# Forget-gate cumulative sum moved to split float32r matmuls over a table rounded in place

A Trainium2 kernel in raw Bass, reviewed for correctness before it was run.

## The reference

~~~python
import jax, jax.numpy as jnp
from jax import lax
import numpy as np
D_MODEL = 1024
BATCH = 1
SEQ = 512
DEPTH = 1
D_PLE = 256
HEAD_DIM = 64
ROPE_DIM = HEAD_DIM // 4
ROPE_THETA = 500000.0
N_HEADS_A = 8
N_HEADS_B = 8
WIDTH_A = N_HEADS_A * HEAD_DIM
WIDTH_B = N_HEADS_B * HEAD_DIM
N_IDX_HEADS = 8
IDX_DIM = 64
TOPK_MAX = 256
Q_BLOCK = 128
EPS = 1e-6
NEG = -1e30
SPLITS = (WIDTH_A, HEAD_DIM, HEAD_DIM, WIDTH_A,
          N_IDX_HEADS * IDX_DIM, IDX_DIM, N_IDX_HEADS,
          WIDTH_B, WIDTH_B, WIDTH_B, N_HEADS_B, WIDTH_B)
D_IN = sum(SPLITS)
def _offsets():
    offs, acc = [], 0
    for w in SPLITS[:-1]:
        acc += w
        offs.append(acc)
    return offs
def rmsnorm(x, g):
    xf = x.astype(jnp.float32)
    y = xf * lax.rsqrt(jnp.mean(xf * xf, axis=-1, keepdims=True) + EPS) * g.astype(jnp.float32)
    return y.astype(x.dtype)
def partial_rope(x, pos):
    half = ROPE_DIM // 2
    freqs = ROPE_THETA ** (-jnp.arange(half, dtype=jnp.float32) / half)
    ang = pos.astype(jnp.float32)[:, None] * freqs[None, :]
    cos = jnp.cos(ang)[None, :, None, :]
    sin = jnp.sin(ang)[None, :, None, :]
    x1 = x[..., :half].astype(jnp.float32)
    x2 = x[..., half:ROPE_DIM].astype(jnp.float32)
    rot = jnp.concatenate([x1 * cos - x2 * sin, x2 * cos + x1 * sin], axis=-1).astype(x.dtype)
    return jnp.concatenate([rot, x[..., ROPE_DIM:]], axis=-1)
def to_blocks(t):
    B, S = t.shape[:2]
    t = t.reshape((B, S // Q_BLOCK, Q_BLOCK) + t.shape[2:])
    return jnp.moveaxis(t, 1, 0)
def from_blocks(t):
    t = jnp.moveaxis(t, 0, 1)
    return t.reshape((t.shape[0], t.shape[1] * t.shape[2]) + t.shape[3:])
def dsa_branch(qa, ka, va, qi, ki, wi):
    B, S = ka.shape[:2]
    topk = min(TOPK_MAX, S // 4)
    nb = S // Q_BLOCK
    key_pos = jnp.arange(S)
    scale = HEAD_DIM ** -0.5
    def block(args):
        blk, q_blk, qi_blk, wi_blk = args
        q_pos = blk * Q_BLOCK + jnp.arange(Q_BLOCK)
        causal = key_pos[None, :] <= q_pos[:, None]
        dots = jnp.einsum('bqhd,bsd->bqhs', qi_blk, ki)
        score = jnp.einsum('bqhs,bqh->bqs', jax.nn.relu(dots).astype(jnp.float32),
                           wi_blk.astype(jnp.float32))
        score = jnp.where(causal[None], score, -jnp.inf)
        _, sel = lax.top_k(score, topk)
        k_sel = jax.vmap(lambda k, i: k[i])(ka, sel)
        v_sel = jax.vmap(lambda v, i: v[i])(va, sel)
        logits = jnp.einsum('bqhd,bqkd->bhqk', q_blk, k_sel).astype(jnp.float32) * scale
        valid = sel <= q_pos[None, :, None]
        logits = jnp.where(valid[:, None], logits, NEG)
        probs = jax.nn.softmax(logits, axis=-1).astype(v_sel.dtype)
        return jnp.einsum('bhqk,bqkd->bqhd', probs, v_sel)
    out = lax.map(block, (jnp.arange(nb), to_blocks(qa), to_blocks(qi), to_blocks(wi)))
    return from_blocks(out)
def fox_branch(qb, kb, vb, log_f):
    B, S = qb.shape[:2]
    nb = S // Q_BLOCK
    key_pos = jnp.arange(S)
    scale = HEAD_DIM ** -0.5
    c = jnp.cumsum(log_f, axis=1)
    c_k = jnp.transpose(c, (0, 2, 1))
    def block(args):
        blk, q_blk, cq_blk = args
        q_pos = blk * Q_BLOCK + jnp.arange(Q_BLOCK)
        causal = key_pos[None, :] <= q_pos[:, None]
        logits = jnp.einsum('bqhd,bshd->bhqs', q_blk, kb).astype(jnp.float32) * scale
        logits = logits + jnp.transpose(cq_blk, (0, 2, 1))[..., None] - c_k[:, :, None, :]
        logits = jnp.where(causal[None, None], logits, NEG)
        probs = jax.nn.softmax(logits, axis=-1).astype(vb.dtype)
        return jnp.einsum('bhqs,bshd->bqhd', probs, vb)
    out = lax.map(block, (jnp.arange(nb), to_blocks(qb), to_blocks(c)))
    return from_blocks(out)
def first_inputs(seed: int = 0) -> dict:
    key = jax.random.key(seed)
    ks = jax.random.split(key, 14)
    f32 = jnp.float32
    nrm = lambda k, shape, fan_in: jax.random.normal(k, shape, f32) * (fan_in ** -0.5)
    x = jax.random.normal(ks[0], (BATCH, SEQ, D_MODEL), f32)
    p = jax.random.normal(ks[1], (DEPTH, BATCH, SEQ, D_PLE), f32)
    w_in = nrm(ks[2], (DEPTH, D_MODEL, D_IN), D_MODEL)
    b_forget = jax.random.uniform(ks[3], (DEPTH, N_HEADS_B), f32, 1.0, 5.0)
    w_branch_a = nrm(ks[4], (DEPTH, WIDTH_A, D_MODEL), WIDTH_A)
    w_branch_b = nrm(ks[5], (DEPTH, WIDTH_B, D_MODEL), WIDTH_B)
    w_merge = nrm(ks[6], (DEPTH, D_MODEL, 2 * D_MODEL), D_MODEL)
    w_out = nrm(ks[7], (DEPTH, D_MODEL, D_MODEL), D_MODEL)
    g_pre = 1.0 + 0.02 * jax.random.normal(ks[8], (DEPTH, D_MODEL), f32)
    g_post = 1.0 + 0.02 * jax.random.normal(ks[9], (DEPTH, D_MODEL), f32)
    w_ple = nrm(ks[10], (DEPTH, D_PLE, D_MODEL), D_PLE)
    w_ple_gate = nrm(ks[11], (DEPTH, D_MODEL, D_MODEL), D_MODEL)
    g_ple = 1.0 + 0.02 * jax.random.normal(ks[12], (DEPTH, D_MODEL), f32)
    return {"x": x, "p": p, "w_in": w_in, "b_forget": b_forget,
            "w_branch_a": w_branch_a, "w_branch_b": w_branch_b, "w_merge": w_merge,
            "w_out": w_out, "g_pre": g_pre, "g_post": g_post, "w_ple": w_ple,
            "w_ple_gate": w_ple_gate, "g_ple": g_ple}
def first_block(x, p, w_in, b_forget, w_branch_a, w_branch_b, w_merge, w_out,
              g_pre, g_post, w_ple, w_ple_gate, g_ple):
    B, S, _ = x.shape
    pos = jnp.arange(S)
    offs = _offsets()
    idx_scale = (N_IDX_HEADS ** -0.5) * (IDX_DIM ** -0.5)
    for i in range(DEPTH):
        h = rmsnorm(x, g_pre[i])
        proj = h @ w_in[i]
        (qa, ka, va, gate_a, qi, ki, wi, qb, kb, vb, fb, gate_b) = jnp.split(proj, offs, axis=-1)
        qa = partial_rope(qa.reshape(B, S, N_HEADS_A, HEAD_DIM), pos)
        ka = partial_rope(ka.reshape(B, S, 1, HEAD_DIM), pos).reshape(B, S, HEAD_DIM)
        qi = partial_rope(qi.reshape(B, S, N_IDX_HEADS, IDX_DIM), pos)
        ki = partial_rope(ki.reshape(B, S, 1, IDX_DIM), pos).reshape(B, S, IDX_DIM)
        wi = wi * idx_scale
        att_a = dsa_branch(qa, ka, va, qi, ki, wi).reshape(B, S, WIDTH_A)
        y_a = (att_a * jax.nn.silu(gate_a)) @ w_branch_a[i]
        log_f = jax.nn.log_sigmoid(fb.astype(jnp.float32) + b_forget[i].astype(jnp.float32))
        att_b = fox_branch(qb.reshape(B, S, N_HEADS_B, HEAD_DIM),
                           kb.reshape(B, S, N_HEADS_B, HEAD_DIM),
                           vb.reshape(B, S, N_HEADS_B, HEAD_DIM), log_f).reshape(B, S, WIDTH_B)
        y_b = (att_b * jax.nn.silu(gate_b)) @ w_branch_b[i]
        m_a, m_b = jnp.split(jax.nn.sigmoid(h @ w_merge[i]), 2, axis=-1)
        out = (m_a * y_a + m_b * y_b) @ w_out[i]
        x = x + rmsnorm(out, g_post[i])
        e = p[i] @ w_ple[i]
        gate = jax.nn.sigmoid(x @ w_ple_gate[i])
        x = x + rmsnorm(gate * e, g_ple[i])
    return x
ROPE_THETA_2 = 10000.0
BLOCK = 128
SWA_HEADS = 8
SWA_KV_HEADS = 2
SWA_GROUP = SWA_HEADS // SWA_KV_HEADS
WINDOW = 128
MLA_HEADS = 8
MLA_NOPE_DIM = 64
MLA_ROPE_DIM = 32
MLA_V_DIM = 64
MLA_QK_DIM = MLA_NOPE_DIM + MLA_ROPE_DIM
Q_LORA_RANK = 384
KV_LORA_RANK = 256
D_FF = -(-8 * D_MODEL // (3 * 256)) * 256
IN_SIZES = [
    SWA_HEADS * HEAD_DIM,
    SWA_KV_HEADS * HEAD_DIM,
    SWA_KV_HEADS * HEAD_DIM,
    Q_LORA_RANK,
    KV_LORA_RANK,
    MLA_ROPE_DIM,
    D_MODEL,
    D_MODEL,
]
IN_WIDTH = int(sum(IN_SIZES))
IN_OFFSETS = [int(v) for v in np.cumsum(IN_SIZES)[:-1]]
def rmsnorm_2(x, g):
    xf = x.astype(jnp.float32)
    xf = xf * lax.rsqrt(jnp.mean(xf * xf, axis=-1, keepdims=True) + EPS)
    return (xf * g.astype(jnp.float32)).astype(x.dtype)
def rope_tables(seq, dim):
    inv = ROPE_THETA_2 ** (-jnp.arange(0, dim, 2, dtype=jnp.float32) / dim)
    ang = jnp.arange(seq, dtype=jnp.float32)[:, None] * inv[None, :]
    return jnp.cos(ang)[:, None, :], jnp.sin(ang)[:, None, :]
def apply_rope(x, cos, sin):
    xf = x.astype(jnp.float32)
    x1, x2 = jnp.split(xf, 2, axis=-1)
    out = jnp.concatenate([x1 * cos - x2 * sin, x2 * cos + x1 * sin], axis=-1)
    return out.astype(x.dtype)
def swa_sink_attention(q, k, v, sinks):
    B, S = q.shape[0], q.shape[1]
    nb = S // BLOCK
    qb = q.reshape(B, nb, BLOCK, SWA_KV_HEADS, SWA_GROUP, HEAD_DIM)
    def band(t):
        tp = jnp.pad(t, ((0, 0), (BLOCK, 0), (0, 0), (0, 0)))
        tb = tp.reshape(B, nb + 1, BLOCK, SWA_KV_HEADS, HEAD_DIM)
        return jnp.concatenate([tb[:, :-1], tb[:, 1:]], axis=2)
    kw, vw = band(k), band(v)
    s = jnp.einsum('bnqhgd,bnkhd->bnhgqk', qb, kw,
                   preferred_element_type=jnp.float32) * (HEAD_DIM ** -0.5)
    qi = jnp.arange(BLOCK)[:, None]
    kj = jnp.arange(2 * BLOCK)[None, :]
    diff = qi - kj + BLOCK
    band_ok = (diff >= 0) & (diff < WINDOW)
    kpos = jnp.arange(nb)[:, None] * BLOCK + kj - BLOCK
    mask = band_ok[None] & (kpos >= 0)[:, None, :]
    s = jnp.where(mask[None, :, None, None], s, -jnp.inf)
    sink = sinks.astype(jnp.float32).reshape(1, 1, SWA_KV_HEADS, SWA_GROUP, 1, 1)
    m = jnp.maximum(jnp.max(s, axis=-1, keepdims=True), sink)
    p = jnp.exp(s - m)
    denom = jnp.sum(p, axis=-1, keepdims=True) + jnp.exp(sink - m)
    p = (p / denom).astype(v.dtype)
    o = jnp.einsum('bnhgqk,bnkhd->bnqhgd', p, vw)
    return o.reshape(B, S, SWA_HEADS * HEAD_DIM)
def mla_attention(q_nope, q_rope, k_nope, k_rope, v):
    B, S = q_nope.shape[0], q_nope.shape[1]
    nb = S // BLOCK
    scale = MLA_QK_DIM ** -0.5
    kpos = jnp.arange(S)
    def to_blocks(t):
        return jnp.moveaxis(t.reshape(B, nb, BLOCK, *t.shape[2:]), 1, 0)
    def one_block(args):
        qn, qr, n = args
        s = (jnp.einsum('bqhd,bkhd->bhqk', qn, k_nope, preferred_element_type=jnp.float32)
             + jnp.einsum('bqhr,bkr->bhqk', qr, k_rope, preferred_element_type=jnp.float32)) * scale
        qpos = n * BLOCK + jnp.arange(BLOCK)
        causal = kpos[None, :] <= qpos[:, None]
        s = jnp.where(causal[None, None], s, -jnp.inf)
        p = jax.nn.softmax(s, axis=-1).astype(v.dtype)
        return jnp.einsum('bhqk,bkhd->bqhd', p, v)
    o = lax.map(one_block, (to_blocks(q_nope), to_blocks(q_rope), jnp.arange(nb)))
    return jnp.moveaxis(o, 0, 1).reshape(B, S, MLA_HEADS * MLA_V_DIM)
def second_inputs(seed: int = 0) -> dict:
    key = jax.random.key(seed)
    ks = jax.random.split(key, 17)
    f32 = jnp.float32
    def w(k, shape, fan_in):
        return jax.random.normal(k, shape, f32) * (fan_in ** -0.5)
    def gain(k, shape):
        return 1.0 + 0.02 * jax.random.normal(k, shape, f32)
    L = DEPTH
    return {
        "x": jax.random.normal(ks[0], (BATCH, SEQ, D_MODEL), f32),
        "mix_norm_g": gain(ks[1], (L, D_MODEL)),
        "w_in": w(ks[2], (L, D_MODEL, IN_WIDTH), D_MODEL),
        "swa_sinks": 0.5 * jax.random.normal(ks[3], (L, SWA_HEADS), f32),
        "q_norm_g": gain(ks[4], (L, Q_LORA_RANK)),
        "w_uq": w(ks[5], (L, Q_LORA_RANK, MLA_HEADS * MLA_QK_DIM), Q_LORA_RANK),
        "kv_norm_g": gain(ks[6], (L, KV_LORA_RANK)),
        "w_ukv": w(ks[7], (L, KV_LORA_RANK, MLA_HEADS * (MLA_NOPE_DIM + MLA_V_DIM)), KV_LORA_RANK),
        "w_o_swa": w(ks[8], (L, SWA_HEADS * HEAD_DIM, D_MODEL), SWA_HEADS * HEAD_DIM),
        "w_o_mla": w(ks[9], (L, MLA_HEADS * MLA_V_DIM, D_MODEL), MLA_HEADS * MLA_V_DIM),
        "w_out": w(ks[10], (L, D_MODEL, D_MODEL), D_MODEL),
        "ffn_norm_g": gain(ks[11], (L, D_MODEL)),
        "w_gate": w(ks[12], (L, D_MODEL, D_FF), D_MODEL),
        "w_up": w(ks[13], (L, D_MODEL, D_FF), D_MODEL),
        "w_down": w(ks[14], (L, D_FF, D_MODEL), D_FF),
        "final_norm_g": gain(ks[15], (D_MODEL,)),
    }
def second_block(x, mix_norm_g, w_in, swa_sinks, q_norm_g, w_uq, kv_norm_g, w_ukv,
              w_o_swa, w_o_mla, w_out, ffn_norm_g, w_gate, w_up, w_down, final_norm_g):
    B, S = x.shape[0], x.shape[1]
    cos_a, sin_a = rope_tables(S, HEAD_DIM)
    cos_b, sin_b = rope_tables(S, MLA_ROPE_DIM)
    for l in range(DEPTH):
        h = rmsnorm_2(x, mix_norm_g[l])
        proj = h @ w_in[l]
        qa, ka, va, q_lat, kv_lat, k_r, g_a, g_b = jnp.split(proj, IN_OFFSETS, axis=-1)
        qa = apply_rope(qa.reshape(B, S, SWA_HEADS, HEAD_DIM), cos_a, sin_a)
        ka = apply_rope(ka.reshape(B, S, SWA_KV_HEADS, HEAD_DIM), cos_a, sin_a)
        va = va.reshape(B, S, SWA_KV_HEADS, HEAD_DIM)
        o_a = swa_sink_attention(qa, ka, va, swa_sinks[l])
        cq = rmsnorm_2(q_lat, q_norm_g[l])
        qb = (cq @ w_uq[l]).reshape(B, S, MLA_HEADS, MLA_QK_DIM)
        q_nope, q_rope = jnp.split(qb, [MLA_NOPE_DIM], axis=-1)
        q_rope = apply_rope(q_rope, cos_b, sin_b)
        ckv = rmsnorm_2(kv_lat, kv_norm_g[l])
        kvb = (ckv @ w_ukv[l]).reshape(B, S, MLA_HEADS, MLA_NOPE_DIM + MLA_V_DIM)
        k_nope, vb = jnp.split(kvb, [MLA_NOPE_DIM], axis=-1)
        k_rope = apply_rope(k_r[:, :, None, :], cos_b, sin_b)[:, :, 0, :]
        o_b = mla_attention(q_nope, q_rope, k_nope, k_rope, vb)
        y = jax.nn.sigmoid(g_a) * (o_a @ w_o_swa[l]) + jax.nn.sigmoid(g_b) * (o_b @ w_o_mla[l])
        x = x + y @ w_out[l]
        h = rmsnorm_2(x, ffn_norm_g[l])
        x = x + (jax.nn.silu(h @ w_gate[l]) * (h @ w_up[l])) @ w_down[l]
    return rmsnorm_2(x, final_norm_g)
def setup_inputs(seed=0):
    out = dict(first_inputs(seed))
    for name, value in second_inputs(seed + 1).items():
        if name != "x":
            out[name + "_2"] = value
    return out
def reference(
    x, p, w_in, b_forget, w_branch_a, w_branch_b, w_merge, w_out, g_pre, g_post, w_ple,
    w_ple_gate, g_ple, mix_norm_g_2, w_in_2, swa_sinks_2, q_norm_g_2, w_uq_2, kv_norm_g_2,
    w_ukv_2, w_o_swa_2, w_o_mla_2, w_out_2, ffn_norm_g_2, w_gate_2, w_up_2, w_down_2,
    final_norm_g_2,
):
    x = first_block(
        x, p, w_in, b_forget, w_branch_a, w_branch_b, w_merge, w_out, g_pre, g_post, w_ple,
        w_ple_gate, g_ple,
    )
    return second_block(
        x, mix_norm_g_2, w_in_2, swa_sinks_2, q_norm_g_2, w_uq_2, kv_norm_g_2, w_ukv_2,
        w_o_swa_2, w_o_mla_2, w_out_2, ffn_norm_g_2, w_gate_2, w_up_2, w_down_2, final_norm_g_2,
    )
_drawn_inputs = setup_inputs
def setup_inputs(seed=0):
    import zlib
    import numpy as np
    out = dict(_drawn_inputs(seed))
    spreads = {}
    factors = {'g_post': 4.427,
     'g_ple': 4.707,
     'mix_norm_g_2': 8.0,
     'swa_sinks_2': 182.463,
     'q_norm_g_2': 8.0,
     'kv_norm_g_2': 8.0,
     'ffn_norm_g_2': 5.708,
     'final_norm_g_2': 23.931}
    for name, (base, spread) in spreads.items():
        noise = np.random.default_rng([zlib.crc32(name.encode()), seed]).standard_normal(out[name].shape)
        drawn = base * np.exp(spread * noise) if base else spread * noise
        out[name] = __import__('jax').numpy.asarray(drawn.astype(out[name].dtype))
    for name, factor in factors.items():
        out[name] = (out[name] * factor).astype(out[name].dtype)
    return out
~~~

## The kernel before

This version passed the check below.

Parts that the change does not touch are left out, as marked.

~~~python
from contextlib import ExitStack
import numpy as np
import concourse.bass as bass
from concourse import mybir
F32 = mybir.dt.float32
F32R = mybir.dt.float32r
BF16 = mybir.dt.bfloat16
ALU = mybir.AluOpType
ACT = mybir.ActivationFunctionType
P = 128
S = 512
NB = S // P
D = 1024
KD = D // P
DH = 64
H = 8
WA = H * DH
TOPK = min(256, S // 4)
EPS = 1e-6
NEG = -1e30
TAKEN = -3e38
D_PLE = 256
QR, KVR, MR = 384, 256, 32
MQK = DH + MR
DFF = 2816
CH = 2048
O_QA, O_KA, O_GA, O_QI, O_KI = 0, 512, 640, 1152, 1664
O_QB, O_KB, O_VB, O_FB, O_GB = 1736, 2248, 2760, 3272, 3280
O2_Q, O2_KV, O2_QL, O2_KVL, O2_GA, O2_GB = 0, 512, 768, 1152, 1440, 2464
SM_W = 208
SM_KI, SM_WI, SM_FB, SM_KA, SM_VA = 0, 64, 72, 80, 144
_C = {}
# ... lines 33 to 37 left out
CST_W = _at
GV = {"pre": 0, "post": 8, "ple": 16, "mix": 24, "ffn": 32, "q": 40, "kv": 43}
GV_W = 45
X_PIECES = ((0, 1), (1, 2), (2, 4), (4, 6), (6, 8))
W_PIECES = ((0, 1), (1, 2), (2, 4), (4, 6), (6, 8))
WARM = 10
# ... lines 44 to 125 left out
CHUNKS, UNITS = plan_weights()
LAST_OF = {f + n - 1: name for name, (f, n, _, _) in UNITS.items()}
# ... lines 128 to 139 left out
ATT = {n: Attn(n, i, k) for i, (n, k) in enumerate((("fox", causal_keys), ("dsa", causal_keys),
                                                    ("swa", band_keys), ("mla", causal_keys)))}
NU = NB * H
SIDE = {"fox": ("ga", "qa"), "dsa": ("m0", "m1"), "swa": ("n0", "n1"), "mla": ("n2", "n3")}
# ... lines 144 to 147 left out
SIDE_ALL, SIDE_FROM = 32, 2
SIDE_NEXT = {"fox": 38, "dsa": 38, "swa": 36, "mla": 38}
SIDE_FIRST = {"fox": 8, "dsa": 8, "swa": 10, "mla": 16}
SIDE_TAIL = {"fox": ((29, 2),), "dsa": ((29, 2),), "swa": ((25, 1), (35, 2)), "mla": ((22, 1),)}
SIDE_HI = {"fox": (20, 27), "dsa": (20, 27), "swa": (16, 24), "mla": (11, 19)}
SIDE_LO = {"fox": ((20, 21, 22, 23), (27, 28, 29, 30)), "dsa": ((20, 21, 22, 23), (27, 28, 29, 30)),
# ... lines 154 to 161 left out
PAIR_HI_AT, PAIR_LO_AT = {6: 2, 14: 3}, {6: 2, 14: 3}
ROUNDS_KA, ROUNDS_PAIR, ROUNDS_VB, ROUNDS_NEXT = 2, 7, 1, 2
PT_W = NB * (NB + 1)
RING = 5
LAG_R, LAG_T, LAG_HI, LAG_LO, LAG_PV = 2, 4, 4, 5, 8
# ... lines 167 to 219 left out
USE = plan_banks()
def build(nc, dram, out):
    ctx = ExitStack()
    with ctx:
        def sb(name, shape, dt=F32):
            return ctx.enter_context(nc.sbuf_tensor(name, shape, dt))
        def sem(name):
            return ctx.enter_context(nc.semaphore(name))
        def place(name, offset, shape, dt=F32):
            with ExitStack() as st:
                if offset:
                    st.enter_context(nc.sbuf_tensor("below_" + name, [P, int(offset * 256)], F32))
                return st.enter_context(nc.sbuf_tensor(name, shape, dt))
        rT = sb("rT", [P, NB])
        ident = sb("ident", [P, P])
        ident16 = sb("ident16", [P, P], BF16)
        diag16 = sb("diag16", [P, P], BF16)
        ones = sb("ones", [P, P])
        gv = sb("gv", [P, GV_W])
        mx = sb("mx", [P, NU])
        nbias = sb("nbias", [P, NU])
        sums = sb("sums", [P, NU])
        rsum = sb("rsum", [P, NU])
        m8 = sb("m8", [P, 3, 8])
        snk = sb("snk", [P, 2, H])
        bfg = sb("bfg", [P, H])
        lf = sb("lf", [P, 4, NB * H])
        qs = sb("qs", [P, 2, H])
        sb("pad", [P, 104])
        w_raw = sb("w_raw", [P, 2, CH])
        w_hi = sb("w_hi", [P, 2, CH], F32R)
        w_lo = sb("w_lo", [P, 2, CH], F32R)
        aH = sb("aH", [P, KD, S], F32R)
        aL = sb("aL", [P, KD, S], F32R)
        rB = sb("rB", [P, S])
        ssum = sb("ssum", [P, S])
        sq = sb("sq", [P, 2, S])
        cst = place("cst", 106.5, [P, CST_W - P])
        xT = place("xT", 0, [P, KD, S])
        tmI = place("tmI", 16, [P, NB, S])
        spI = place("spI", 24, [P, NB, H, P], F32R)
        qiS = place("qiS", 40, [P, H, S], F32R)
        kiS = place("kiS", 56, [P, 2, S], F32R)
        kdI = place("kdI", 60, [P, 2, NB, P], F32R)
        kaS = place("kaS", 64, [P, 2, S], F32R)
        vaS = place("vaS", 68, [P, NB, 2, DH], F32R)
        sm = place("sm", 94, [P, NB, SM_W])
        rp = place("rp", 104, [P, 2, 256])
        sc = place("sc", 72, [P, 9 * P])
        sp = place("sp", 78, [P, RING, S])
        attB = place("attB", 90, [P, NB, S])
        low_rows, low_rows2 = place("low_rows", 88, [DH, S]), place("low_rows2", 60, [DH, S])
        attA = place("attA", 98, [P, NB, S])
        cT = place("cT", 102, [H, S])
        qbT, kbT = place("qbT", 0, [P, NB, S]), place("kbT", 8, [P, NB, S])
        fQ, fK = place("fQ", 16, [P, 2, S], F32R), place("fK", 20, [P, 2, 2, S], F32R)
        tQ, tK = place("tQ", 102, [P, S]), place("tK", 104, [P, S])
        oddQ, oddK = place("oddQ", 123, [P, S]), place("oddK", 125, [P, S])
        vbS = place("vbS", 28, [P, NB, H, 2, DH], F32R)
        pT = place("pT", 44, [P, 2, PT_W, P], F32R)
        cB = place("cB", 98, [P, 2, S])
        tmA = place("tmA", 0, [P, NB, S])
        qaS = place("qaS", 8, [P, H, S], F32R)
# ... lines 283 to 323 left out
        NF = DFF // P
        fH, fL = place("fH", 16, [P, NF, S], F32R), place("fL", 60, [P, NF, S], F32R)
        fg, fu = place("fg", 104, [P, 2, S]), place("fu", 108, [P, 2, S])
        gfin = place("gfin", 104, [P, D])
        xr = xT[:, :, :].rearrange("p a b -> p (a b)").rearrange("p (b d) -> p b d", b=NB)
        oT, eT = yB, yA
        def tab(name):
            o, w = _C[name]
            return cst[:, o - P:o - P + w]
        def rope_tab(name, half):
            return tab(name).rearrange("p (b f) -> p b f", b=NB)
        bank = [ctx.enter_context(nc.psum_tensor(f"bank{i}", [P, S], F32)) for i in range(8)]
        filled = [sem(f"filled{i}") for i in range(8)]
        emptied = [sem(f"emptied{i}") for i in range(8)]
        w_landed = [sem(f"w_landed{i}") for i in range(2)]
        w_hi_ready, w_lo_ready, w_used = sem("w_hi_ready"), sem("w_lo_ready"), sem("w_used")
        x_landed = [sem(f"x_landed{i}") for i in range(len(X_PIECES))]
        qi_landed = [sem(f"qi_landed{i}") for i in range(len(W_PIECES))]
        qi_hi, qi_lo = sem("qi_hi"), sem("qi_lo")
        gains_landed, cst_landed, small_landed, p_landed = sem("gains_landed"), sem("cst_landed"), sem("small_landed"), sem("p_landed")
        ones_ready, half_ready = sem("ones_ready"), sem("half_ready")
        sq_ready, sum_ready, rt_ready = sem("sq_ready"), sem("sum_ready"), sem("rt_ready")
        diag_ready = sem("diag_ready")
        a_hi_ready, a_lo_ready = sem("a_hi_ready"), sem("a_lo_ready")
        roped, kr_copied = sem("roped"), sem("kr_copied")
        logf_ready, cum_stored = sem("logf_ready"), sem("cum_stored")
        cum_landed = [sem(f"cum_landed{i}") for i in range(2)]
        lf_in, lf_ln = sem("lf_in"), sem("lf_ln")
        relued = sem("relued")
        qb_scaled = sem("qb_scaled")
        biased, exped = sem("biased"), sem("exped")
        u_mul, u_hi_ready, u_lo_ready = sem("u_mul"), sem("u_hi_ready"), sem("u_lo_ready")
        gate_ready = sem("gate_ready")
        split_hi, split_lo, v_lo_ready = sem("split_hi"), sem("split_lo"), sem("v_lo_ready")
        row_inv, scaled, sinked, p_hi = sem("row_inv"), sem("scaled"), sem("sinked"), sem("p_hi")
        pair_hi_ready, pair_lo_ready = sem("pair_hi_ready"), sem("pair_lo_ready")
        head_landed = [sem(f"head_landed{i}") for i in range(2)]
        mla_hi_ready, mla_lo_ready = sem("mla_hi_ready"), sem("mla_lo_ready")
        x_back, x_stored = sem("x_back"), sem("x_stored")
        sg_ready, z_ready = sem("sg_ready"), sem("z_ready")
        p_hi_ready, p_lo_ready = sem("p_hi_ready"), sem("p_lo_ready")
        x_new, y_ready = sem("x_new"), sem("y_ready")
        ql_sq, ql_r, ql_scaled = sem("ql_sq"), sem("ql_r"), sem("ql_scaled")
        c_hi_ready, c_lo_ready = sem("c_hi_ready"), sem("c_lo_ready")
        mk_ready = sem("mk_ready")
        ff_act, ff_prod, ff_hi, ff_lo = sem("ff_act"), sem("ff_prod"), sem("ff_hi"), sem("ff_lo")
        fin_ready, fin_sq, fin_rms, stored = sem("fin_ready"), sem("fin_sq"), sem("fin_rms"), sem("stored")
        dve_step, act_step = sem("dve_step"), sem("act_step")
        rows_moved = sem("rows_moved")
        x_dram = nc.dram_tensor("x_scratch", (P, KD * S), F32, kind="Internal").ap()
        cum_dram = nc.dram_tensor("cum_scratch", (H, S), F32, kind="Internal").ap()
# ... lines 375 to 412 left out
        def qi_step(buf, k):
            return buf[:, k // 4, 512 * (k % 4):512 * (k % 4) + 512]
        def qi_ready(eng, part_, k):
            steps_ready, chunks_ready = ((qi_hi, w_hi_ready), (qi_lo, w_lo_ready))[part_]
            if k % 4 == 3:
                eng.wait_ge(chunks_ready, k // 4 + 1)
            else:
                eng.wait_ge(steps_ready, 3 * (k // 4) + k % 4 + 1)
        def qi_done(ins, part_, k):
            steps_ready, chunks_ready = ((qi_hi, w_hi_ready), (qi_lo, w_lo_ready))[part_]
            ins.then_inc(chunks_ready if k % 4 == 3 else steps_ready, 1)
# ... lines 424 to 432 left out
        def _(sp_):
# ... lines 434 to 465 left out
            for c in range(2, len(CHUNKS)):
                load(c)
                if c == UNITS["sm"][0]:
                    sp_.dma_start(ident[:], dram["cst"][:, 0:P]).then_inc(cst_landed, 16)
                    sp_.dma_start(cst[:], dram["cst"][:, P:]).then_inc(cst_landed, 16)
                if c == UNITS["vb"][0]:
                    wait_emptied(sp_, "cum", 0)
                    sp_.dma_start(cum_dram, cT[:, :]).then_inc(cum_stored, 16)
                    sp_.wait_ge(cum_stored, 16)
# ... lines 475 to 504 left out
        def _(pool):
# ... lines 506 to 508 left out
            def lo_through(c_end):
                for c in range(next_chunk[0], min(c_end + 1, len(CHUNKS))):
# ... lines 511 to 518 left out
                    pool.tensor_tensor(out=w_lo[:, c % 2, 0:n], in0=w_raw[:, c % 2, 0:n],
                                       in1=w_hi[:, c % 2, 0:n].bitcast(F32), op=ALU.subtract).then_inc(w_lo_ready, 1)
                    next_chunk[0] = c + 1
            for u, t, c in (("qb", qbT, UNITS["kb"][0] + 1), ("kb", kbT, UNITS["vb"][0])):
# ... lines 523 to 553 left out
            def split_pair(j):
                for p, t in enumerate((qbT, kbT)):
                    pool.wait_ge(pair_hi_ready, 2 * j + p + 1)
                    pool.tensor_tensor(out=pair_lo(p, j), in0=t[:, j, :], in1=pair_hi(p, j).bitcast(F32),
                                       op=ALU.subtract).then_inc(pair_lo_ready, 1)
            def split_head(h, parts=(0, 1)):
                for p in parts:
                    t, m_ = ((mqT, mQ), (mkT, mK))[p]
                    pool.wait_ge(mla_hi_ready, 2 * h + p + 1)
                    pool.tensor_tensor(out=m_[0:MQK, h % 2, 1, :], in0=t[0:MQK, h, :],
                                       in1=m_[0:MQK, h % 2, 0, :].bitcast(F32), op=ALU.subtract).then_inc(mla_lo_ready, 1)
                    pool.wait_ge(mla_lo_ready, 2 * h + p + 1)
            lo_through(UNITS["vb"][0] + 1)
# ... lines 567 to 582 left out
        def _(act):
            nxt = [2]
            def hi_through(c_end):
                for c in range(nxt[0], min(c_end + 1, len(CHUNKS))):
                    n = CHUNKS[c][0] * CHUNKS[c][1]
                    act.wait_ge(w_landed[c % 2], landed[c])
                    if c >= 2:
                        wait_used(act, c - 2)
                    act.activation(w_hi[:, c % 2, 0:n], w_raw[:, c % 2, 0:n], ACT.Copy).then_inc(w_hi_ready, 1)
                    nxt[0] = c + 1
            def ahead(unit):
# ... lines 594 to 626 left out
            def exps(name, sc_, pt, rows):
                a = ATT[name]
                scale = MQK ** -0.5 if name == "mla" else DH ** -0.5
                for i in range(NU + LAG_PV + 1):
                    if i > LAG_PV and (i - LAG_PV) % NB == 0:
# ... lines 632 to 634 left out
                        wait_filled(act, name + ".o", h)
                        act.activation(rows[:, :], bank_of(name + ".o", h)[DH:P, :], ACT.Copy).then_inc(rows_moved, 1)
                    if LAG_HI <= i < NU + LAG_HI:
                        u = i - LAG_HI
                        if u % NB == 0 and u >= 2 * NB:
                            wait_filled(act, name + ".o", u // NB - 2)
                        wait_filled(act, name + ".t", u)
                        act.activation(p_views(a, u, pt, 0), t_view(a, u), ACT.Copy).then_inc(p_hi, 1)
                    if 0 <= i < NU:
                        h, b = a.units[i]
# ... lines 645 to 652 left out
                    for n, at in enumerate(SIDE_HI[name]):
                        if at <= i < at + 2:
                            hi_half(UNITS[SIDE[name][1]][0] + n, i - at)
                    if name == "dsa" and i > NU:
                        silu((i - NU - 1) // NB, (i - NU - 1) % NB)
                    if name == "mla" and i > NU:
                        gate_sigmoid(2, i - NU - 1)
                    if SIDE_NEXT[name] <= i < SIDE_NEXT[name] + 2:
                        hi_half(UNITS[SIDE[name][1]][0] + 2, i - SIDE_NEXT[name])
            def split_high(tm_, st, n_roped):
                act.wait_ge(roped, n_roped)
                for b in range(NB):
                    act.activation(st[:, b, :, 0:DH], tm_[:, b, :].rearrange("p (h d) -> p h d", h=H),
                                   ACT.Copy).then_inc(split_hi, 1)
            def once_high(dst, src):
                act.activation(dst, src, ACT.Copy).then_inc(split_hi, 1)
            def twice_high(dst, src):
                for c in range(2):
                    act.activation(dst[:, :, c * DH:(c + 1) * DH], src, ACT.Copy).then_inc(split_hi, 1)
            act.wait_ge(ones_ready, 1)
            act.activation(qs[:, 0, 0:1], ones[:, 0:1], ACT.Square)
            act.wait_ge(gains_landed, 16)
            for j in range(KD + 1):
                if j < KD:
                    act.wait_ge(x_landed[piece_of(X_PIECES, j)], 16)
                    act.activation(aH[:, j, :], xT[:, j, :], ACT.Copy, scale=gv[:, GV["pre"] + j:GV["pre"] + j + 1]).then_inc(a_hi_ready, 1)
                    act.wait_ge(qi_landed[piece_of(W_PIECES, j)], 16)
                    qi_done(act.activation(qi_step(w_hi, j), qi_step(w_raw, j), ACT.Copy), 0, j)
                if j >= 1:
                    square(1, j - 1, xT[:, j - 1, :])
            hi_through(UNITS["sm"][0])
            rms(1)
            act.wait_ge(rt_ready, 1)
            ahead("qi")
            for b in range(NB):
                evac("qi", b, tmI[:, b, :], scale=rT[:, b:b + 1])
            ahead("sm")
            for b in range(2):
                evac("sm", b, sm[:, b, :], src=bank_of("sm", b)[:, 0:SM_W], scale=rT[:, b:b + 1])
            split_high(tmI, spI, 1)
            for b in range(2, NB):
                evac("sm", b, sm[:, b, :], src=bank_of("sm", b)[:, 0:SM_W], scale=rT[:, b:b + 1])
            hi_through(UNITS["sm"][0] + UNITS["sm"][1] + 1)
            act.wait_ge(lf_in, 1)
            act.activation(lf[:, 1, :], lf[:, 1, :], ACT.Exp).then_inc(act_step, 1)
            act.wait_ge(act_step, 1)
            act.activation(lf[:, 1, :], lf[:, 1, :], ACT.Ln, bias=1.0).then_inc(lf_ln, 1)
            act.wait_ge(roped, 3)
            twice_high(kdI[:, 0], sm[:, :, SM_KI:SM_KI + DH])
            ahead("qb")
            for j in range(NB):
                evac("qb", j, qbT[:, j, :])
            wait_filled(act, "t.ki", 1)
            twice_high(kdI[:, 0], sm[:, :, SM_KA:SM_KA + DH])
            once_high(vaS[:, :, 0, :], sm[:, :, SM_VA:SM_VA + DH])
            for i in range(24):
                h, b = i // 3, 1 + i % 3
                dots = bank_of("idx", i)[:, 0:(b + 1) * P]
                wait_filled(act, "idx", i)
                act.activation(dots, dots, ACT.Relu).then_inc(relued, 1)
            hi_through(UNITS["kb"][0] + 1)
            evac("cum", 0, cT[:, :], src=bank_of("cum", 0)[0:H, :], scale=-8.0)
            ahead("kb")
            for j in range(NB):
                evac("kb", j, kbT[:, j, :])
            ahead("vb")
            for b in range(NB):
                wait_filled(act, "vb", b)
                act.activation(vbS[:, b, :, 0, :], bank_of("vb", b)[:].rearrange("p (h d) -> p h d", h=H), ACT.Copy,
                               scale=rT[:, b:b + 1]).then_inc(split_hi, 1)
            hi_through(UNITS["ga"][0] + 1)
# ... lines 724 to 733 left out
            for i in range(8):
                act.wait_ge(u_mul, i + 1)
                act.activation(uH[:, i, :], tmp[:, i % 2, :], ACT.Copy).then_inc(u_hi_ready, 1)
                if i == 3:
                    hi_through(UNITS["m2"][0] + 1)
# ... lines 739 to 748 left out
            def sums_high(base, y, z_hi, next_y, next_w):
                for t in range(KD):
# ... lines 751 to 754 left out
                    act.wait_ge(z_ready, base + t + 1)
                    act.activation(z_hi[t], y[:, t, :], ACT.Copy).then_inc(u_hi_ready, 1)
            sums_high(0, yA, z_hi1, "yb1", "wo0")
            for j in range(2):
                act.wait_ge(p_landed, 16)
                act.activation(pH[:, j, :], pr[:, j, :], ACT.Copy).then_inc(p_hi_ready, 1)
            for n in range(2):
                ahead(f"wo{n}")
# ... lines 763 to 771 left out
            for j in range(KD):
                act.wait_ge(x_new, j + 1)
                act.activation(aH[:, j, :], xT[:, j, :], ACT.Copy).then_inc(a_hi_ready, 1)
                if j == 1:
                    for i in range(NB):
# ... lines 777 to 795 left out
            for j in range(KD):
                act.wait_ge(x_new, 8 + j + 1)
                act.activation(aH[:, j, :], xT[:, j, :], ACT.Copy, scale=gv[:, GV["mix"] + j:GV["mix"] + j + 1]).then_inc(a_hi_ready, 1)
                square(4, j, xT[:, j, :])
            hi_through(UNITS["skv"][0])
# ... lines 801 to 840 left out
            for i in range(2):
                ahead(f"ukv{i}")
                for b in range(NB):
                    src = bank_of(f"ukv{i}", b)[:].rearrange("p (h d) -> p h d", h=4)
                    wait_filled(act, f"ukv{i}", b)
                    act.activation(mk[i][:, b, :, 0:DH], src[:, :, 0:DH], ACT.Copy).then_inc(mk_ready, 1)
                    act.activation(mvS[:, b, 4 * i:4 * i + 4, 0, :], src[:, :, DH:2 * DH], ACT.Copy).then_inc(split_hi, 1)
            hi_through(UNITS["n2"][0] + 1)
            for i in range(2):
# ... lines 850 to 853 left out
            for i in range(8):
                o = (oA, oB)[i // 4]
                act.wait_ge(*att_done("swa" if i < 4 else "mla"))
                act.activation(uH2[:, i, :], o[:, i % 4, :], ACT.Copy).then_inc(u_hi_ready, 1)
                if i == 3:
                    ahead("za0")
# ... lines 860 to 863 left out
            for j in range(KD):
                if j % 4 == 0:
                    ahead(f"wp{j // 4}")
                wait_emptied(act, f"wp{j // 4}", j % 4)
                act.activation(aH[:, j, :], xT[:, j, :], ACT.Copy, scale=gv[:, GV["ffn"] + j:GV["ffn"] + j + 1]).then_inc(a_hi_ready, 1)
                square(5, j, xT[:, j, :])
            hi_through(UNITS["f1"][0])
            rms(5)
            for f in range(DFF // 256):
# ... lines 873 to 876 left out
                for j in range(2):
                    t = 2 * f + j
                    act.wait_ge(ff_prod, t + 1)
                    act.activation(fH[:, t, :], fg[:, j, :], ACT.Copy).then_inc(ff_hi, 1)
            for i in range(0, 8, 2):
                if i == 0:
# ... lines 883 to 892 left out
        def _(dve):
            steps, ropes = [0], [0]
            def link(ins):
                steps[0] += 1
                ins.then_inc(dve_step, 1)
                dve.wait_ge(dve_step, steps[0])
            def once_low(dst, hi, src):
                splits[0] += 1
                dve.wait_ge(split_hi, splits[0])
                dve.tensor_tensor(out=dst, in0=src, in1=hi.bitcast(F32), op=ALU.subtract).then_inc(split_lo, 1)
            def mult(o, a, b):
                return dve.tensor_tensor(out=o, in0=a, in1=b, op=ALU.mult)
# ... lines 905 to 1016 left out
            def split_low(tm_, st):
                for b in range(NB):
                    splits[0] += 1
                    dve.wait_ge(split_hi, splits[0])
                    dve.tensor_tensor(out=st[:, b, :, DH:P], in0=tm_[:, b, :].rearrange("p (h d) -> p h d", h=H),
                                      in1=st[:, b, :, 0:DH].bitcast(F32), op=ALU.subtract).then_inc(split_lo, 1)
            def twice_low(dst, hi, src):
                splits[0] += 2
                dve.wait_ge(split_hi, splits[0])
                for c in range(2):
                    dve.tensor_tensor(out=dst[:, :, c * DH:(c + 1) * DH], in0=src,
                                      in1=hi[:, :, c * DH:(c + 1) * DH].bitcast(F32), op=ALU.subtract).then_inc(split_lo, 1)
            def blend(base, names, y, part, z_hi, z_lo, gates):
                def low(t):
                    dve.wait_ge(u_hi_ready, 2 * base + 8 + t + 1)
                    dve.tensor_tensor(out=z_lo[t], in0=y[:, t, :], in1=z_hi[t].bitcast(F32),
                                      op=ALU.subtract).then_inc(u_lo_ready, 1)
                for half in range(2):
                    a, b = (f"{n}{half}" for n in names)
# ... lines 1036 to 1052 left out
            for j in range(KD + 1):
                if j < KD:
                    dve.wait_ge(a_hi_ready, j + 1)
                    dve.scalar_tensor_tensor(out=aL[:, j, :], in0=xT[:, j, :], scalar=gv[:, GV["pre"] + j:GV["pre"] + j + 1],
                                             in1=aH[:, j, :].bitcast(F32), op0=ALU.mult, op1=ALU.subtract).then_inc(a_lo_ready, 1)
                    qi_ready(dve, 0, j)
                    qi_done(dve.tensor_tensor(out=qi_step(w_lo, j), in0=qi_step(w_raw, j), in1=qi_step(w_hi, j).bitcast(F32),
                                              op=ALU.subtract), 1, j)
                if j >= 1:
                    add_sq(1, j - 1)
            dve.wait_ge(cst_landed, 32)
            rms(1)
            dve.tensor_copy(ident16[:], ident[:])
            dve.tensor_copy(diag16[:], tab("causal")[:, 3 * P:4 * P]).then_inc(half_ready, 1)
            dve.wait_ge(small_landed, 32)
            tm4 = tmI[:, :, :].rearrange("p b (h d) -> p b h d", h=H)
            for b in range(NB):
                wait_emptied(dve, "qi", b)
            rope_blocks(tm4, H, 8, "1", rp)
            split_low(tmI, spI)
            for b in range(NB):
                wait_emptied(dve, "sm", b)
            z = lf[:, 0, :].rearrange("p (b h) -> p b h", b=NB)
            link(dve.tensor_tensor(out=z, in0=sm[:, :, SM_FB:SM_FB + H],
                                   in1=bfg[:, :].rearrange("p (o h) -> p o h", o=1).broadcast_to([P, NB, H]), op=ALU.add))
            dve.scalar_tensor_tensor(out=lf[:, 1, :], in0=lf[:, 0, :], scalar=-1.0, in1=lf[:, 0, :],
                                     op0=ALU.mult, op1=ALU.min).then_inc(lf_in, 1)
            for o in (SM_KI, SM_KA):
                rope_blocks(sm[:, :, o:o + DH].rearrange("p b (h d) -> p b h d", h=1), 1, 8, "1", rp)
            twice_low(kdI[:, 1], kdI[:, 0], sm[:, :, SM_KI:SM_KI + DH])
            link(dve.tensor_scalar(sm[:, :, SM_WI:SM_WI + H], sm[:, :, SM_WI:SM_WI + H], (H ** -0.5) * (DH ** -0.5),
                                   None, ALU.mult))
            link(dve.tensor_scalar(lf[:, 2, :], lf[:, 0, :], 0.0, None, ALU.min))
            for j in range(H):
                evac("t.qi", j, qiS[:, j, :])
            for j in range(2):
                evac("t.ki", j, kiS[:, j, :])
            twice_low(kdI[:, 1], kdI[:, 0], sm[:, :, SM_KA:SM_KA + DH])
            once_low(vaS[:, :, 1, :], vaS[:, :, 0, :], sm[:, :, SM_VA:SM_VA + DH])
            dve.wait_ge(lf_ln, 1)
            dve.tensor_tensor(out=lf[:, 3, :], in0=lf[:, 2, :], in1=lf[:, 1, :], op=ALU.subtract).then_inc(logf_ready, 1)
            span = {1: (0, 2 * P), 2: (2 * P, 5 * P), 3: (5 * P, 9 * P)}
            for i in range(24):
                h, b = i // 3, 1 + i % 3
                lo, hi = span[b]
                w = sm[:, b, SM_WI + h:SM_WI + h + 1]
                dve.wait_ge(relued, i + 1)
                if h:
                    wait_emptied(dve, "idx", i - 3)
                empties(dve.scalar_tensor_tensor(out=sc[:, lo:hi], in0=bank_of("idx", i)[:, 0:hi - lo], scalar=w,
                                                 in1=sc[:, lo:hi] if h else tab("causal")[:, (3 - b) * P:4 * P],
                                                 op0=ALU.mult, op1=ALU.add), "idx", i)
            for i in range(21, 24):
                wait_emptied(dve, "idx", i)
            def top_rounds(n):
                for r in range(n):
                    for b in range(1, NB):
                        lo, hi = span[b]
                        ins = dve.max(out=m8[:, b - 1, :], in_=sc[:, lo:hi])
                    link(ins)
                    for b in range(1, NB):
                        lo, hi = span[b]
                        ins = dve.match_replace(out=sc[:, lo:hi], in_to_replace=m8[:, b - 1, :], in_values=sc[:, lo:hi],
                                                imm_value=TAKEN)
                    link(ins)
            top_rounds(ROUNDS_KA)
            for j in range(2):
# ... lines 1120 to 1125 left out
            for b in range(NB):
# ... lines 1127 to 1130 left out
                empties(dve.scalar_tensor_tensor(out=vbS[:, b, :, 1, :], in0=bank_of("vb", b)[:].rearrange("p (h d) -> p h d", h=H),
                                                 scalar=rT[:, b:b + 1], in1=vbS[:, b, :, 0, :].bitcast(F32),
                                                 op0=ALU.mult, op1=ALU.subtract), "vb", b)
            def fox_bias(h, b):
                if b == 0:
# ... lines 1136 to 1152 left out
            for i in range(9):
# ... lines 1154 to 1161 left out
                if i >= 1:
                    dve.wait_ge(u_hi_ready, i)
                    dve.tensor_tensor(out=uL[:, i - 1, :], in0=tmp[:, (i - 1) % 2, :],
                                      in1=uH[:, i - 1, :].bitcast(F32), op=ALU.subtract).then_inc(u_lo_ready, 1)
            for q in range(8, 16):
                gate_tile(f"m{q // NB}", q % NB, gates1[q])
            blend(0, ("ya", "yb"), yA, yB, z_hi1, z_lo1, gates1)
            for j in range(2):
                dve.wait_ge(p_hi_ready, j + 1)
                dve.tensor_tensor(out=pL[:, j, :], in0=pr[:, j, :], in1=pH[:, j, :].bitcast(F32),
                                  op=ALU.subtract).then_inc(p_lo_ready, 1)
            def residual(n, gname, after, gnext):
                for j in range(9):
# ... lines 1175 to 1184 left out
            def low_x(n, j, gnext):
                dve.wait_ge(a_hi_ready, 8 * n + j + 1)
                g = 1.0 if gnext is None else gv[:, GV[gnext] + j:GV[gnext] + j + 1]
                dve.scalar_tensor_tensor(out=aL[:, j, :], in0=xT[:, j, :], scalar=g, in1=aH[:, j, :].bitcast(F32),
                                         op0=ALU.mult, op1=ALU.subtract).then_inc(a_lo_ready, 1)
            for j in range(8):
                add_sq(2, j)
# ... lines 1192 to 1276 left out
            for i in range(8):
# ... lines 1278 to 1281 left out
                dve.tensor_tensor(out=uL2[:, i, :], in0=o[:, i % 4, :], in1=uH2[:, i, :].bitcast(F32),
                                  op=ALU.subtract).then_inc(u_lo_ready, 1)
            blend(8, ("za", "zb"), yA2, yB2, z_hi, z_lo, gates2)
            dve.wait_ge(x_back, 32)
# ... lines 1286 to 1294 left out
            for f in range(DFF // 256):
# ... lines 1296 to 1306 left out
                for j in range(2):
                    t = 2 * f + j
                    dve.wait_ge(ff_hi, t + 1)
                    dve.tensor_tensor(out=fL[:, t, :], in0=fg[:, j, :], in1=fH[:, t, :].bitcast(F32),
                                      op=ALU.subtract).then_inc(ff_lo, 1)
            for i in range(1, 8, 2):
                if i == 1:
# ... lines 1314 to 1332 left out
        def _(pe):
# ... lines 1334 to 1476 left out
            for k in range(KD):
                if k == KD - 1:
                    norm(1)
                for m in range(3):
# ... lines 1481 to 1487 left out
                    for j in range(NB):
# ... lines 1489 to 1491 left out
                        ins = pe.matmul(bank_of("qi", j)[:], (aH, aL, aH)[m][:, k, tok], qi_step((w_hi, w_hi, w_lo)[m], k),
                                        start=(k == 0 and m == 0), stop=(k == KD - 1 and m == 2), skip_group_check=True)
                        if k == KD - 1 and m == 2:
                            fills(ins, "qi", j)
                        elif k == 3 and m == 2 and j == NB - 1:
                            ins.then_inc(w_used, 1)
            spread(1)
            gemm("sm", aH, aL, True)
            first = UNITS["qb"][0]
            for k in range(CHUNKS[first][0]):
                for j in range(NB):
                    part("qb", first, j, aH, aL, False, None, 0, k, k + 1)
            pe.wait_ge(cst_landed, 32)
            pe.wait_ge(half_ready, 1)
            pe.wait_ge(split_lo, NB)
# ... lines 1507 to 1511 left out
                        pe.wait_ge(split_lo, NB + 2)
                    turn_tile("t.ki", j - 2, lambda b: kdI[:, j - 2, b, :].bitcast(F32))
                part("qb", first + 1, j, aH, aL, False, None, 0, 0, CHUNKS[first + 1][0])
            first = UNITS["kb"][0]
            kb_steps = [(k, j) for k in range(CHUNKS[first][0]) for j in range(NB)]
            def kb(at, to):
                for k, j in kb_steps[at:to]:
                    part("kb", first, j, aH, aL, False, None, 0, k, k + 1)
            for j in range(H):
                wait_emptied(pe, "t.qi", j)
            for j in range(2):
                wait_emptied(pe, "t.ki", j)
            for i in range(24):
                h, b = i // 3, 1 + i % 3
                o = open_bank("idx", i)[:, 0:(b + 1) * P]
                for m in range(2):
                    ins = pe.matmul(o, qiS[:, h, b * P:(b + 1) * P], kiS[:, m, 0:(b + 1) * P], start=m == 0, stop=m == 1)
                fills(ins, "idx", i)
                if i % 3 == 2:
                    kb(i // 3, i // 3 + 1)
            kb(8, 16)
            pe.wait_ge(split_lo, NB + 4)
            for j in range(2):
                turn_tile("t.ka", j, lambda b: kdI[:, j, b, :].bitcast(F32))
            pe.wait_ge(logf_ready, 1)
            o = open_bank("cum", 0)
            for jb in range(NB):
                ins = pe.matmul(o[0:H, :], lf[:, 3, jb * H:(jb + 1) * H], tab("cum")[:, (3 - jb) * P:(3 - jb) * P + S],
                                start=(jb == 0), stop=(jb == NB - 1))
            fills(ins, "cum", 0)
            for j in range(NB):
                part("kb", first + 1, j, aH, aL, False, None, 0, 0, CHUNKS[first + 1][0])
            gemm("vb", aH, aL, True)
            side("fox", 0, SIDE_FIRST["fox"])
            attention("fox", stacked(lambda h: fQ[:, h % 2, :], lambda h, m: fK[:, h % 2, m, :]),
                      lambda h, kb: vbS[:, kb, h, :, :], sp, pT, "vb")
            first = UNITS["gb"][0]
            for k in range(CHUNKS[first][0]):
                for j in range(NB):
                    part("gb", first, j, aH, aL, False, None, 0, k, k + 1)
            for j in range(H):
                if j == 0:
                    pe.wait_ge(split_lo, 2 * NB + 5)
                turn_tile("t.qa", j, lambda b: spA[:, b, j, :].bitcast(F32))
                if j % 2:
                    part("gb", first + 1, j // 2, aH, aL, False, None, 0, 0, CHUNKS[first + 1][0])
            side("dsa", 0, SIDE_FIRST["dsa"])
            for j in range(H):
                wait_emptied(pe, "t.qa", j)
            attention("dsa", stacked(lambda h: qaS[:, h, :], lambda h, m: kaS[:, m, :]),
                      lambda h, kb: vaS[:, kb, :, :], sp, pT)
            for n in range(2, 4):
                gemm(f"m{n}", aH, aL, False)
# ... lines 1565 to 1576 left out
            for j in range(NB, KD):
                part("e", e_chunk, j, pH, pL, False, None, 0, 0, 2)
            gemm("pg0", aH, aL, False, a_ready(1), by_rows=True)
            gemm("pg1", aH, aL, False)
            norm(3, 3)
            spread(3, 1)
            keep_busy(open_bank("sq", 0), 3)
            gemm("sq", aH, aL, True, a_ready(2), lambda: norm(4), by_rows=True)
            spread(4)
            gemm("skv", aH, aL, True)
# ... lines 1587 to 1679 left out
NAMES = ["w_in", "w_branch_a", "w_branch_b", "w_merge", "w_out", "w_ple", "w_ple_gate", "b_forget",
         "w_in_2", "swa_sinks_2", "w_uq_2", "w_ukv_2", "w_o_swa_2", "w_o_mla_2", "w_out_2", "w_gate_2",
         "w_up_2", "w_down_2"]
def kernel(**inputs):
# ... lines 1684 to 1694 left out
    dram = {n: nc.dram_tensor(f"in_{n}", a.shape, mybir.dt.from_np(a.dtype), kind="ExternalInput").ap()
            for n, a in arrays.items()}
    out = nc.dram_tensor("out_x", (1, S, D), F32, kind="ExternalOutput").ap()
# ... lines 1698 to 1701 left out
~~~

## The change

The prefix sum of the log forget gates was four plain fp32 matmuls, each running over all 512 output columns, zeros included. The new version splits the log gates into a float32r high part and a float32r remainder. It rounds the 0/1 triangular part of the constant table in place to float32r. Each key block is then multiplied only into the columns at or after it, so the PE does less work at the same precision.

~~~diff
--- before.py
+++ after.py
@@ -244,9 +244,10 @@
         snk = sb("snk", [P, 2, H])
         bfg = sb("bfg", [P, H])
         lf = sb("lf", [P, 4, NB * H])
         qs = sb("qs", [P, 2, H])
-        sb("pad", [P, 104])
+        lf_parts = sb("lf_parts", [P, 2, NB * H], F32R)
+        sb("pad", [P, 40])
         w_raw = sb("w_raw", [P, 2, CH])
         w_hi = sb("w_hi", [P, 2, CH], F32R)
         w_lo = sb("w_lo", [P, 2, CH], F32R)
         aH = sb("aH", [P, KD, S], F32R)
@@ -254,8 +255,10 @@
         rB = sb("rB", [P, S])
         ssum = sb("ssum", [P, S])
         sq = sb("sq", [P, 2, S])
         cst = place("cst", 106.5, [P, CST_W - P])
+        cum_at = _C["cum"][0] + 3 * P - P
+        cum_table = place("cum_table", 106.5 + cum_at / 256, [P, S], F32R)
         xT = place("xT", 0, [P, KD, S])
         tmI = place("tmI", 16, [P, NB, S])
         spI = place("spI", 24, [P, NB, H, P], F32R)
         qiS = place("qiS", 40, [P, H, S], F32R)
@@ -345,8 +348,9 @@
         sq_ready, sum_ready, rt_ready = sem("sq_ready"), sem("sum_ready"), sem("rt_ready")
         diag_ready = sem("diag_ready")
         a_hi_ready, a_lo_ready = sem("a_hi_ready"), sem("a_lo_ready")
         roped, kr_copied = sem("roped"), sem("kr_copied")
+        cum_rounded = sem("cum_rounded")
         logf_ready, cum_stored = sem("logf_ready"), sem("cum_stored")
         cum_landed = [sem(f"cum_landed{i}") for i in range(2)]
         lf_in, lf_ln = sem("lf_in"), sem("lf_ln")
         relued = sem("relued")
@@ -692,8 +696,10 @@
             split_high(tmI, spI, 1)
             for b in range(2, NB):
                 evac("sm", b, sm[:, b, :], src=bank_of("sm", b)[:, 0:SM_W], scale=rT[:, b:b + 1])
             hi_through(UNITS["sm"][0] + UNITS["sm"][1] + 1)
+            act.wait_ge(cst_landed, 32)
+            act.activation(cum_table[:], tab("cum")[:, 3 * P:], ACT.Copy).then_inc(cum_rounded, 1)
             act.wait_ge(lf_in, 1)
             act.activation(lf[:, 1, :], lf[:, 1, :], ACT.Exp).then_inc(act_step, 1)
             act.wait_ge(act_step, 1)
             act.activation(lf[:, 1, :], lf[:, 1, :], ACT.Ln, bias=1.0).then_inc(lf_ln, 1)
@@ -1089,9 +1095,12 @@
                 evac("t.ki", j, kiS[:, j, :])
             twice_low(kdI[:, 1], kdI[:, 0], sm[:, :, SM_KA:SM_KA + DH])
             once_low(vaS[:, :, 1, :], vaS[:, :, 0, :], sm[:, :, SM_VA:SM_VA + DH])
             dve.wait_ge(lf_ln, 1)
-            dve.tensor_tensor(out=lf[:, 3, :], in0=lf[:, 2, :], in1=lf[:, 1, :], op=ALU.subtract).then_inc(logf_ready, 1)
+            link(dve.tensor_tensor(out=lf[:, 3, :], in0=lf[:, 2, :], in1=lf[:, 1, :], op=ALU.subtract))
+            link(dve.tensor_copy(lf_parts[:, 0, :], lf[:, 3, :]))
+            dve.tensor_tensor(out=lf_parts[:, 1, :], in0=lf[:, 3, :], in1=lf_parts[:, 0, :].bitcast(F32),
+                              op=ALU.subtract).then_inc(logf_ready, 1)
             span = {1: (0, 2 * P), 2: (2 * P, 5 * P), 3: (5 * P, 9 * P)}
             for i in range(24):
                 h, b = i // 3, 1 + i % 3
                 lo, hi = span[b]
@@ -1532,13 +1541,16 @@
             kb(8, 16)
             pe.wait_ge(split_lo, NB + 4)
             for j in range(2):
                 turn_tile("t.ka", j, lambda b: kdI[:, j, b, :].bitcast(F32))
+            pe.wait_ge(cum_rounded, 1)
             pe.wait_ge(logf_ready, 1)
             o = open_bank("cum", 0)
             for jb in range(NB):
-                ins = pe.matmul(o[0:H, :], lf[:, 3, jb * H:(jb + 1) * H], tab("cum")[:, (3 - jb) * P:(3 - jb) * P + S],
-                                start=(jb == 0), stop=(jb == NB - 1))
+                later = cum_table[:, 0:S - jb * P]
+                for part_ in range(2):
+                    ins = pe.matmul(o[0:H, jb * P:S], lf_parts[:, part_, jb * H:(jb + 1) * H], later,
+                                    start=(jb == 0 and part_ == 0), stop=(jb == NB - 1 and part_ == 1), skip_group_check=True)
             fills(ins, "cum", 0)
             for j in range(NB):
                 part("kb", first + 1, j, aH, aL, False, None, 0, 0, CHUNKS[first + 1][0])
             gemm("vb", aH, aL, True)
~~~

## The check

The check is the build for the chip, then a run in the instruction-level simulator with its race detector on. The run must end, and the outputs must be finite and agree with the reference within bounds. The ways it can end:

A. it passes
B. a data race: two accesses to the same memory (SBUF, PSUM or DRAM) that nothing orders, a PSUM bank conflict among them
C. a semaphore race: a wait that different increments can meet, or an increment or clear that is not ordered with a wait and can change what the wait sees
D. deadlock or hang: instructions wait on each other for ever, whether the build finds the cycle, the simulator stops, or the run times out
E. NaN or inf turns up in an output or on the way
F. wrong values: finite, but they differ from the reference by more than the check allows
G. a read of memory that was never written or still holds another tile's data, or an access out of bounds
H. the build refuses the kernel: no space, an operand or instruction that the hardware rules do not allow, or a check of the builder such as low-precision accumulation
I. the chip stops the program with an error

## The review, before the run

**Table placement.** `cum_at = _C["cum"][0] + 3 * P - P` is the float offset of column 3P of the table inside `cst`, because `tab` subtracts P in the same way. `place` computes `int(offset * 256)` with offset `106.5 + cum_at / 256`. That is 27264 + cum_at exactly, since division by 256 is exact in floating point. `cum_table` therefore covers the bytes of `tab("cum")[:, 3 * P:]` and needs no new space. The old code read up to `3P + S`, so the table has at least 7P columns. The copy's shapes match if it has exactly 7P. The width is in omitted lines, but nothing in the old code needed more.

**In-place rounding.** The constant DMA writes this range. ACT waits `cst_landed` at 32, which is the total of the two DMAs on that semaphore. ACT then reads and writes identical addresses in one instruction, as the existing Exp on `lf[:, 1, :]` does. PE reads after `pe.wait_ge(cum_rounded, 1)`, and there is one increment. The DVE reads of `causal` and the rope tables are other columns of `cst`. Later tenants of these bytes, such as `fu`, already had to follow the old PE read. The new ACT write precedes the new PE read, so that order still holds.

**Deadlock.** SP issues the constant DMAs right after loading the first `sm` chunk. ACT reaches its new wait after `hi_through` has consumed later chunks. DVE waited on the same semaphore before `rms(1)`. PE's wait on `cum_rounded` closes no cycle, because the ACT copy needs nothing from the cum matmuls.

**lf_parts.** It has 2 × 32 = 64 floats and `pad` drops from 104 to 40, so everything after it keeps its address. Both parts are fully written. `link` puts a semaphore wait between the subtraction into `lf[:, 3, :]`, the copy to part 0 and the remainder. The remainder carries `logf_ready`. Part 0 was already waited for by then, so one wait on PE covers both parts. `link` counts itself through `steps[0]`, so two more links shift nothing in the visible code.

**Indexing.** Block jb formerly used columns `(3-jb)*P + s`. The table is zero for its first 3P columns and triangular from there on. For s < jb·P the product was zero. For s = jb·P + c the old column is 3P + c, which is `cum_table[:, c]`. The new slices have widths 512, 384, 256 and 128 on both the output and the moving side.

**PSUM.** The first matmul (jb 0, part 0) has `start` and writes all 512 columns of partitions 0–7. It clears the bank's bits and then sets every column. The other seven matmuls have no start and add where the bits are set. The Trainium skill's PSUM page gives this accumulate rule. The last matmul carries `fills`, and matmuls finish in order. `evac` reads only `[0:H, :]`, all of it written. `open_bank` still guards the bank. Columns before 384 never see a `stop` matmul, but `skip_group_check=True` is set, and the skill states that last_mm has no effect on hardware.

**Dtypes.** Both matmul operands are F32R, and each is produced by an instruction whose output is F32R: the ACT copy, the DVE copy and the DVE subtract. Column counts are even and output starts at partition 0. A stationary operand only 8 columns wide in float32r has no visible precedent here, though the same width ran in fp32.

**Numerics.** Zeros and ones survive rounding. High plus rounded remainder keeps nearly fp32 precision, products with 1 are exact and accumulation is fp32. The result feeds only the fox logits, not the top-k selection.

**Least trusted.** The partial-column accumulation group, together with the narrow float32r stationary operand, is the least trusted part; the operand would fail as a builder refusal if it failed. A hidden extra reader of `tab("cum")` would be the next risk.

Chances: A 0.91, B 0.02, C 0.005, D 0.01, E 0.005, F 0.015, G 0.005, H 0.025, I 0.005.

Forecast: A.

## The result

The version read memory that it had not written, or went out of bounds.

~~~text
RuntimeError: Attempt to read data for sbuf tensor cst (id: 32) accessed memory that's potentially conflicting with
  - cum_table (line 232, 
~~~

## The repair

A later version passed the same check. Against the failing version:

~~~diff
--- before.py
+++ after.py
@@ -250,20 +250,19 @@
         w_raw = sb("w_raw", [P, 2, CH])
         w_hi = sb("w_hi", [P, 2, CH], F32R)
         w_lo = sb("w_lo", [P, 2, CH], F32R)
         aH = sb("aH", [P, KD, S], F32R)
         aL = sb("aL", [P, KD, S], F32R)
         rB = sb("rB", [P, S])
         ssum = sb("ssum", [P, S])
         sq = sb("sq", [P, 2, S])
         cst = place("cst", 106.5, [P, CST_W - P])
-        cum_at = _C["cum"][0] + 3 * P - P
-        cum_table = place("cum_table", 106.5 + cum_at / 256, [P, S], F32R)
+        cum_table = place("cum_table", 127, [P, S], F32R)
         xT = place("xT", 0, [P, KD, S])
         tmI = place("tmI", 16, [P, NB, S])
         spI = place("spI", 24, [P, NB, H, P], F32R)
         qiS = place("qiS", 40, [P, H, S], F32R)
         kiS = place("kiS", 56, [P, 2, S], F32R)
         kdI = place("kdI", 60, [P, 2, NB, P], F32R)
         kaS = place("kaS", 64, [P, 2, S], F32R)
         vaS = place("vaS", 68, [P, NB, 2, DH], F32R)
         sm = place("sm", 94, [P, NB, SM_W])
~~~

## Why

**The fault.** These two lines give a second tensor to bytes that `cst` owns:

`cum_at = _C["cum"][0] + 3 * P - P`
`cum_table = place("cum_table", 106.5 + cum_at / 256, [P, S], F32R)`

`place` makes a separate allocation. Its start in floats is `int(offset * 256)` = 27264 + cum_at, and `cst` starts at 106.5 × 256 = 27264. So `cum_table` is the 512 columns of `cst` that `tab("cum")[:, 3 * P:]` names, under another name and dtype. It is not a view of `cst`. Both names are in use at once: other columns of `cst` are still read later, and one instruction uses both names.

`act.activation(cum_table[:], tab("cum")[:, 3 * P:], ACT.Copy).then_inc(cum_rounded, 1)`

Its input is read through `cst` and its output is written through `cum_table`, on the same bytes.

**The message.** The tool complains of a read "for sbuf tensor cst" of memory "potentially conflicting with" `cum_table`. Counting from the diff's line 244 (`snk`), line 232 is the `return` of `place`, where `cum_table` was allocated. So the read went through `cst` and met bytes now attributed to `cum_table`. The fault is one of ownership; no value was reported wrong.

**What is not settled.** The printed message is cut off and does not name the reading instruction. The copy above is the one visible read through `cst` of exactly those bytes, because the old matmul read through `tab("cum")` is gone. A later read of these columns in the omitted lines, after the copy had written them, would fit the same message. Allocation alone is not the trigger: `place` closes its `ExitStack` on return, and `fu`, placed at 108, already overlapped `cst` in the version that passed. The evidence does not show how the checker orders the read and write inside one instruction.

**The repair.** It removes `cum_at` and places the table at 127, that is floats 32512 to 33023. This is directly after `oddK`, which starts at 125 and takes 2 units. `CST_W` is omitted, so the end of `cst` cannot be computed here. Since the unchanged copy passes with this address, the new place is evidently clear of the bytes it reads. `tab("cum")[:, 3 * P:]` now stays with `cst`, and the rounded copy has bytes of its own. Either candidate reader is cured, because no read through `cst` meets `cum_table` any more.

Whether a wrong value was prevented is another matter. A copy in place of zeros and ones would leave the same numbers, if the table holds only those; its contents are omitted. In that case the repair removes an alias that the checker rejects and corrects no result.

**What had nothing to do with it.** The repair touches only those two placement lines. The `lf_parts` split, its `link` calls, the smaller `pad`, the wait on `cst_landed`, `cum_rounded`, the narrowed columns, the partial accumulation group and the 8-column F32R stationary operand all stand in the version that passed.

## On a chip

No harm on a chip is shown, and it was not run there: the copy reads and writes the same addresses in one ScalarE instruction, as the passing Exp on `lf[:, 1, :]` does, and zeros and ones would survive the rounding. This rests on the code and on the unprinted contents of the table; the objection shown is the simulator's.

## The review in hindsight

The review found the alias, saying that `cum_table` "covers the bytes of `tab("cum")[:, 3 * P:]` and needs no new space", and then passed it.

If the copy is the refused read, the step that went wrong is "ACT then reads and writes identical addresses in one instruction, as the existing Exp on `lf[:, 1, :]` does." The Exp uses one tensor for input and output. The new copy uses two allocations. It was assumed, without checking, that equal addresses make the two cases equal to a simulator that refuses reads of bytes belonging to another tensor.

The visible code showed the difference. To look at the same data in another way, the kernel uses views or Python names: `.bitcast(F32)`, `xr = xT[:, :, :].rearrange(...)`, `oT, eT = yB, yA`. `place` builds a fresh `sbuf_tensor`. A read through `cst` of bytes that the simulator counts as another tensor's is case G, which got 0.005.

The review then checked engine order and later tenants of the bytes, which settle races but not ownership. The place it trusted least, the partial accumulation group with the narrow F32R operand, is unchanged in the version that passed. Its second risk, "a hidden extra reader of `tab("cum")`", came near, since such a reader could also produce this message.

## What to carry to other kernels

When a change allocates a new tensor on top of a live one to save space or change dtype, ask under which name each byte is written and under which name it is read. Correct semaphores and identical addresses do not satisfy a simulator that tracks which tensor owns the bytes. Where the old name is still read after the new one has written its bytes, give the converted copy its own free bytes, as the passing version did.
